# A change to a kernel

A Trainium2 kernel in Tile. Each change is traced through the code before it is run; then its result is given, and at the end why.

## The inputs

From the reference program:

~~~python
D_MODEL = 2048
BATCH = 1
SEQ = 512
DEPTH = 2
CHUNK = 64
N_META = 16
D_A = D_MODEL // 2
CONV_WIDTH = 31
H_B = 8
DH_B = D_MODEL // (2 * H_B)
D_C = D_MODEL // 8
H_IDX = 16
D_IDX = 64
TOPK_MAX = 256
Q_BLOCK = 128
N_BUCKETS = 32
MAX_DISTANCE = 128
D_MIX_EVEN = D_A + H_B * DH_B
EVEN_SPLITS = (D_A, D_A, D_A, H_B * DH_B, D_C, H_B * DH_B, H_IDX * D_IDX, D_IDX, H_IDX)
P_EVEN = sum(EVEN_SPLITS)
H_C = 16
DK_C = D_MODEL // H_C
DV_C = D_MODEL // H_C
D_REC = H_C * DK_C
N_EVEN = (DEPTH + 1) // 2
N_ODD = DEPTH // 2
RMS_EPS = 1e-6
LN_EPS = 1e-5
NEG_INF = -1e30
kernel_name = 'chunk_causal_hybrid_conv_dsa_hgrn2'
_drawn_inputs = setup_inputs
def setup_inputs(seed: int = 0) -> dict:
    key = jax.random.key(seed)
    ks = jax.random.split(key, 20)
    nrm = lambda k, shape, s: jax.random.normal(k, shape, jnp.float32) * s
    return {
        'x': nrm(ks[0], (BATCH, SEQ, D_MODEL), 1.0),
        'meta_tokens': nrm(ks[1], (N_META, D_MODEL), 1.0),
        'norm_gain': 1.0 + nrm(ks[2], (DEPTH, D_MODEL), 0.02),
        'final_norm_gain': 1.0 + nrm(ks[3], (D_MODEL,), 0.02),
        'rel_bias_table': nrm(ks[4], (N_BUCKETS, H_B), 0.5),
        'w_in_even': nrm(ks[5], (N_EVEN, D_MODEL, P_EVEN), D_MODEL ** -0.5),
        'conv_w': nrm(ks[6], (N_EVEN, CONV_WIDTH, D_A), CONV_WIDTH ** -0.5),
        'conv_b': nrm(ks[7], (N_EVEN, D_A), 0.01),
        'conv_ln_gain': 1.0 + nrm(ks[8], (N_EVEN, D_A), 0.02),
        'conv_ln_bias': nrm(ks[9], (N_EVEN, D_A), 0.01),
        'kv_norm_gain': 1.0 + nrm(ks[10], (N_EVEN, D_C), 0.02),
        'w_uk': nrm(ks[11], (N_EVEN, H_B, D_C, DH_B), D_C ** -0.5),
        'w_uv': nrm(ks[12], (N_EVEN, H_B, D_C, DH_B), D_C ** -0.5),
        'w_out_even': nrm(ks[13], (N_EVEN, D_MIX_EVEN, D_MODEL), D_MIX_EVEN ** -0.5),
        'w_in_odd': nrm(ks[14], (N_ODD, D_MODEL, 4 * D_REC), D_MODEL ** -0.5),
        'lb_logits': nrm(ks[15], (DEPTH, D_REC), 0.1),
        'rec_norm_gain': 1.0 + nrm(ks[16], (N_ODD, D_REC), 0.02),
        'w_out_odd': nrm(ks[17], (N_ODD, D_REC, D_MODEL), D_REC ** -0.5),
    }
def setup_inputs(seed=0):
    import zlib
    import numpy as np
    out = dict(_drawn_inputs(seed))
    spreads = {}
    factors = {'norm_gain': 2.893,
     'final_norm_gain': 8.64,
     'conv_b': 8.0,
     'conv_ln_gain': 31.73,
     'conv_ln_bias': 58.231,
     'kv_norm_gain': 8.0,
     'lb_logits': 8.0,
     'rec_norm_gain': 25.773}
    for name, (base, spread) in spreads.items():
        noise = np.random.default_rng([zlib.crc32(name.encode()), seed]).standard_normal(out[name].shape)
        drawn = base * np.exp(spread * noise) if base else spread * noise
        out[name] = __import__('jax').numpy.asarray(drawn.astype(out[name].dtype))
    for name, factor in factors.items():
        out[name] = (out[name] * factor).astype(out[name].dtype)
    return out
~~~

## The kernel

This version passes the check below. Parts that the changes do not touch are left out, as marked.

~~~python
import math
from contextlib import ExitStack
import numpy as np
import concourse.bass as bass
import concourse.bass_isa as bass_isa
import concourse.tile as tile
from concourse import mybir
from concourse._compat import with_exitstack
F32 = mybir.dt.float32
F32R = mybir.dt.float32r
F16 = mybir.dt.float16
U8 = mybir.dt.uint8
# ... lines 13 to 15 left out
OP = mybir.AluOpType
AX = mybir.AxisListType.X
SEQ = 512
NM = 16
T = SEQ + NM
HT = T // 2
D = 2048
KT = D // 128
HB = 8
NB = 4
TOPK = 128
CW = 31
# ... lines 28 to 33 left out
BOFF = 527
LEVELS = (1, 2, 4, 8, 16, 32, 64)
KS, QS = 2.0 ** 14, 1.0
EROLE = {"gt": "em", "gb": "em", "qh": "em", "rstd": "em", "u": "em",
         "z": "ec", "acc": "ec", "sq": "ec",
# ... lines 39 to 45 stand in the diff
V_CW = 48
V_CB = V_CW + 8 * CW
V_LG = V_CB + 8
V_LB = V_LG + 8
V_KV = V_LB + 8
# ... lines 51 to 54 left out
S_KW, S_QI, S_C, S_GLU, S_GQ, S_GA = 0, 3, 1, 11, 27, 43
# ... lines 56 to 58 left out
S_OO = S_G + 16
NS = S_OO + 16
@with_exitstack
def trunk_kernel(ctx: ExitStack, tc: tile.TileContext, x: bass.AP, w: bass.AP, wukv: bass.AP,
# ... lines 63 to 65 left out
    V, S, G, P, Q = nc.vector, nc.scalar, nc.gpsimd, nc.tensor, nc.sync
    def band(level):
        return tc.high_priority(level * 1000000)
    WGT, EVAC, SIDE, CONV = 5, 4, 3, 2
    consts = ctx.enter_context(tc.tile_pool(name="consts", bufs=1, side="left"))
    wpool = ctx.enter_context(tc.tile_pool(name="wpool", bufs=3, side="left"))
    main_ps = ctx.enter_context(tc.tile_pool(name="main_ps", bufs=3, space=bass.MemoryType.PSUM))
    side_ps = ctx.enter_context(tc.tile_pool(name="side_ps", bufs=3, space=bass.MemoryType.PSUM))
    dram = ctx.enter_context(tc.tile_pool(name="dram", bufs=1, space=bass.MemoryType.DRAM))
    def cst(shape, dt, name):
        return consts.tile(shape, dt, name=name, bufs=1)
    def ps1():
        return side_ps.tile([128, 512], F32, name="s1", bufs=4)
    def pso():
        return side_ps.tile([128, 512], F32, name="po", bufs=1)
# ... lines 81 to 84 left out
    Q.dma_start(vec, vecs)
    ident = cst([128, 128], F32, "ident")
    Q.dma_start(ident, ident_in)
# ... lines 88 to 95 left out
    ones_a = ones_of(1.0 / 1024, "ones_a")
    ones_h = cst([128, 128], F32R, "ones_h")
    S.activation(ones_h, ones_c, AF.Copy, scale=2.0)
# ... lines 99 to 102 left out
    eps_l = cst([128, 1], F32, "eps_l")
    V.memset(eps_l, LN_EPS)
    warm_in = wpool.tile([128, 1024], F16, name="wl", bufs=5)[:, :512]
    V.memset(warm_in, 1.0)
    warm = main_ps.tile([128, 512], F32, name="mps", bufs=3)
    for n in [512] * 10 + [264, 264, 512] * 6:
        P.matmul(warm[:, :n], warm_in[:, :128], warm_in[:, :n], start=True, stop=True)
# ... lines 110 to 117 left out
        V.tensor_scalar(u, total.bitcast(I32), 24, 23, op0=OP.logical_shift_right, op1=OP.logical_shift_left)
# ... lines 119 to 128 left out
    with band(WGT + 1):
        for i, (at, n) in enumerate(((V_G0, 16), (V_G1, 16), (V_LG, 8), (V_LB, 8), (V_KV, 2), (V_RG, 16))):
            V.tensor_reduce(vabs[:, i:i + 1], vec[:, at:at + n], axis=AX, op=OP.max, apply_absolute_value=True)
        V.memset(vabs[:, 6:], 0.0)
        all_sum(vmax, vabs, bass_isa.ReduceOp.absmax)
        V.tensor_tensor(vmax, vmax, vmax, op=OP.mult)
# ... lines 135 to 138 left out
        for i, at in enumerate((V_G0, V_G1)):
            V.tensor_scalar(gains[:, i, :], vec[:, at:at + 16], xscale[i][0], None, op0=OP.mult)
    stat = cst([128, 3, 16], F32, "stat")
    with band(WGT + 1):
        V.memset(stat, 0.0)
    with band(CONV):
        V.tensor_scalar(vec[:, V_CW:V_CB], vec[:, V_CW:V_CB], 0.5, None, op0=OP.mult)
    def load_raw(s, pieces=1):
        w32 = wpool.tile([128, 2048], F32, name="w32", bufs=3)
        n = 2048 // pieces
        for i in range(pieces):
            queued["Q"] = Q.dma_start(w32[:, i * n:(i + 1) * n], w[s, :, i * n:(i + 1) * n])
        return w32
    def square_sum(src, ss):
        junk = wpool.tile([128, 2048], BF16, name="junk", bufs=1)
        S.activation(junk[:, :src.shape[-1]], src, AF.Square, accum_out=ss)
# ... lines 155 to 160 left out
        V.tensor_scalar(inv, u, back, None, op0=OP.add)
        return sc.bitcast(F32), inv.bitcast(F32)
    def split_weights(src, sc):
        hi = wpool.tile([128, 1024], F16, name="wh", bufs=5)
        lo = wpool.tile([128, 1024], F16, name="wl", bufs=5)
        queued["S"] = S.activation(hi, src, AF.Identity, scale=sc)
        V.scalar_tensor_tensor(lo, src, sc, hi, op0=OP.mult, op1=OP.subtract)
        return hi, lo
    def behind(name):
        return tc.issue_after(queued[name].ins) if name in queued else ExitStack()
    def load(s, back, keep=None, known=None):
        w32 = load_raw(s)
        if known is None:
            ss = wpool.tile([128, 1], F32, name="ss", bufs=4)
            with behind("S"):
                square_sum(w32, ss)
            total = wpool.tile([128, 1], F32, name="tot", bufs=4) if keep is None else keep
            all_sum(total, ss)
            known = scales(total, back)
# ... lines 180 to 190 stand in the diff
        parts = [(p[:, :sl.stop - sl.start], sl) for p, sl in parts]
        with band(WGT):
            hi, lo, inv = load(s, back, keep, known)
        for n, half in enumerate(order):
            for o, sl in parts:
                for k in range(8):
                    kt = half * 8 + k
                    xh, xl = X[kt]
                    ws = slice(k * 128, k * 128 + 128)
                    if xh.shape[-1] == SEQ:
# ... lines 201 to 207 stand in the diff
        for w32, m, ring in todo:
            ring = [r or bank for r in ring]
            parts = [(r(), sl) for r, sl in zip(ring, columns(True))]
            jobs.append((w32, m, [(p[:, :sl.stop - sl.start], sl) for p, sl in parts]))
            with band(WGT):
# ... lines 213 to 216 left out
        for k in range(KT):
            for w32, m, parts in jobs:
                for o, sl in parts:
                    queued["P"] = P.matmul(o[:m], w32[:, k * 128:k * 128 + m], X[k][:, sl],
                                           start=k == 0, stop=k == KT - 1)
        return [parts for w32, m, parts in jobs]
    def put(dst, parts, inv):
        o = T - dst.shape[-1]
        for p, sl in parts:
            S.activation(dst[:, sl.start - o:sl.stop - o], p[:dst.shape[0]], AF.Identity, scale=inv)
    def evac(dst, parts, rstd):
        o = T - dst.shape[-1]
        for p, sl in parts:
            V.tensor_tensor(dst[:, sl.start - o:sl.stop - o], p[:dst.shape[0]], rstd[:dst.shape[0], sl],
                            op=OP.mult)
    def split_rounded(pool, src):
        xh = pool.tile([128, T], F32R, name="ch", bufs=2)
        xl = pool.tile([128, T], F32R, name="cl", bufs=2)
        S.activation(xh, src, AF.Identity)
        V.tensor_tensor(xl, src, xh.bitcast(F32), op=OP.subtract)
        return xh, xl
    def split(pair, src, scale):
        xh, xl = pair[:, 0, :], pair[:, 1, :]
        S.activation(xh, src, AF.Identity, scale=scale)
        V.scalar_tensor_tensor(xl, src, scale, xh, op0=OP.mult, op1=OP.subtract)
        return xh, xl
    def mean_bcast(ones, src, tmp, n=T, ring=(None, None)):
        pieces = []
        step = HT if n == T else n
        for o in range(0, n, step):
            p = (ring[len(pieces)] or ps1)()
            for j, s in enumerate(src):
                P.matmul(p[:, :step], ones, s[:, o:o + step], start=j == 0, stop=j == len(src) - 1)
            pieces.append((p[:, :step], slice(o, o + step)))
        return pieces
    def rstd_from(pieces, dst, eps, tmp=None):
        for p, sl in pieces:
            S.activation(dst[:, sl], p, AF.Ln, bias=eps)
            done = S.activation(dst[:, sl], dst[:, sl], AF.Exp, scale=-0.5)
            if tmp is not None:
                t = tmp[:, sl]
                S.activation(t, dst[:, sl], AF.Square)
                V.scalar_tensor_tensor(t, p, eps, t, op0=OP.add, op1=OP.mult)
                S.activation(t, t, AF.Identity, scale=-0.5, bias=c15)
                V.tensor_tensor(dst[:, sl], dst[:, sl], t, op=OP.mult)
        return done
    bdram = dram.tile([HB, 16, BL], F32, name="bdram")
    mbd = dram.tile([HB, 128, T], F32, name="mbd")
# ... lines 265 to 267 left out
    def sum_steps(sa, sb, d, first=0):
        k1, k2 = slice(first, first + 1024), slice(1024 - first, 2048 - first)
        a1, a2, b1, b2 = w[sa, :, k1], w[sa, :, k2], w[sb, :, k1], w[sb, :, k2]
        return [[(d[0], b1, 0), (d[2], a1, 0)], [(d[0], b2, 1), (d[2], b1, 1)], [(d[1], d[0], 0)],
                [(d[1], a1, 1)], [(d[3], d[1], 0)], [(d[3], a2, 1)]]
    def waves(first, sums, at=0):
        steps = [sum_steps(first + 2 * p, first + 2 * p + 1, d, at) for p, d in enumerate(sums)]
        return [t for h in range(len(sums) + 5) for p in range(len(sums)) if 0 <= h - p < 6 for t in steps[p][h - p]]
    def send(todo, n, name="G"):
        with band(CONV), behind(name):
            for _ in range(min(n, len(todo))):
                dst, src, add = todo.pop(0)
                G.dma_start(dst, src, accum_op=OP.add if add else OP.bypass)
    xp = ctx.enter_context(tc.tile_pool(name="xp", bufs=KT, side="left"))
    r1 = tc.tile_pool(name="r1", bufs=2, side="left")
    E = r1.__enter__()
    ev = ExitStack()
    epools = {"es": E, "ek": E}
    def et(shape, dt, name, bufs):
        return epools[EROLE.get(name, "es")].tile(shape, dt, name=name, bufs=bufs)
    for role in ("ec", "ei", "em"):
        epools[role] = ev.enter_context(tc.tile_pool(name=role, bufs=2, side="right"))
# ... lines 290 to 294 left out
    with band(WGT + 1):
        for k in range(KT):
            shape, name, bufs = STAGE[k]
            hin = et(shape, F32, name, bufs)
            if len(shape) > 2:
# ... lines 300 to 308 left out
    with band(EVAC):
        for k in range(KT):
# ... lines 311 to 314 left out
            else:
                sq = et([128, T], F32, "sq", 3)
# ... lines 317 to 321 left out
    with band(WGT):
        for k in range(KT):
            t = et([128, T], F32, "sq", 3)
            V.tensor_tensor(t, xin[k], rstd0, op=OP.mult)
            X0.append(split(xp.tile([128, 2, T], F16, name="x", bufs=KT), t, gains[:, 0, k:k + 1]))
# ... lines 327 to 330 left out
    def wk(t):
        return NM + 128 * (t + 1)
# ... lines 333 to 337 left out
    wiT = et([128, NB, NM], F32, "wiT", 1)
    with band(SIDE):
        p = ps1()
        with behind("P"):
          for t in range(NB):
            P.transpose(p[:, t * NM:(t + 1) * NM], kw[64:80, NM + 128 * t:NM + 128 * (t + 1)],
                        ident[64:80, 64:80])
        V.tensor_scalar(wiT.rearrange("p a b -> p (a b)"), p[:, :NB * NM], 1.0 / 32, None, op0=OP.mult)
# ... lines 346 to 348 left out
        kih = epools["ei"].tile([128, T], F32R, name="kih", bufs=1)
        kil = epools["ei"].tile([128, T], F32R, name="kil", bufs=1)
        S.activation(kih, ki, AF.Identity)
        V.tensor_tensor(kil[:64], ki[:64], kih[:64].bitcast(F32), op=OP.subtract)
        V.tensor_tensor(kil[64:], ki[64:], ki[64:], op=OP.subtract)
# ... lines 354 to 358 left out
    for j in range(2):
        c = et([128, T], F32, "gb", 2)
        with band(EVAC):
            evac(c, cps[j], rstd0)
        with band(SIDE):
            sq = et([128, T], F32, "sq", 3)
            S.activation(sq, c, AF.Square)
        cn.append(c)
        csq.append(sq)
    with band(SIDE):
# ... lines 369 to 371 left out
        V.tensor_copy(msk1[:, 0, 0:128:2], ident[:, 0:128:2])
# ... lines 373 to 375 left out
        for o in range(0, BL, 352):
# ... lines 377 to 379 left out
            p = ps1()
            P.matmul(p[:HB, :352], rt, oh[:32, :352], start=True, stop=True)
            S.activation(brow[:HB, :352], p[:HB, :352], AF.Copy)
            G.dma_start(bdram[:, :, o:o + 352], brow[:HB, None, :352].to_broadcast([HB, 16, 352]))
    CX = []
    with band(SIDE):
        rc = et([128, T], F32, "acc", 2)
        rstd_from(mean_bcast(ones_c, csq, None), rc, eps_r, et([128, T], F32, "sq", 3))
        for j in range(2):
            V.scalar_tensor_tensor(cn[j], cn[j], col(V_KV + j), rc, op0=OP.mult, op1=OP.mult)
            CX.append(split_rounded(E, cn[j]))
    blocks = [(0, NM)] + [(NM + 128 * b, 128) for b in range(NB)]
    def keys_values(pr):
        with band(WGT):
            w32 = wpool.tile([128, 2048], F32, name="w32", bufs=3)[:, :1024]
            Q.dma_start(w32, wukv[pr])
            hi = E.tile([128, 1024], F32R, name="uh", bufs=1)
            lo = E.tile([128, 1024], F32R, name="ul", bufs=1)
            S.activation(hi, w32, AF.Copy)
            V.tensor_tensor(lo, w32, hi.bitcast(F32), op=OP.subtract)
            ss = wpool.tile([128, 1], F32, name="ss", bufs=4)
            square_sum(w32[:, 512:], ss)
            all_sum(stat[:, 2, pr:pr + 1], ss)
        Ks = []
        for hh in range(2):
            Kh = et([128, T], F32, "Kh", 3)
            for half in range(2):
                sl = slice(half * HT, half * HT + HT)
                p = ps1()
                n = 0
                for k in range(2):
                    ws = slice((2 * hh + k) * 128, (2 * hh + k + 1) * 128)
                    for a, b in ((hi, 0), (hi, 1), (lo, 0)):
                        P.matmul(p[:, :HT], a[:, ws], CX[k][b][:, sl], start=n == 0, stop=n == 5)
                        n += 1
                S.activation(Kh[:, sl], p[:, :HT], AF.Copy, scale=128.0 ** -0.5)
            Ks.append(Kh)
        Vs = [et([128, 5, 128], F32, "Vt", 3) for _ in range(2)]
        for Vh in Vs:
            G.memset(Vh[:, 0, :], 0.0)
        for i, (s0, ns) in enumerate(blocks):
            p = ps1()
            n = 0
            for k in range(2):
                ws = slice(512 + k * 256, 512 + (k + 1) * 256)
                for a, b in ((hi, 0), (hi, 1), (lo, 0)):
                    P.matmul(p[:ns, :256], CX[k][b][:, s0:s0 + ns], a[:, ws], start=n == 0, stop=n == 5)
                    n += 1
            for hh in range(2):
                S.activation(Vs[hh][:ns, i, :], p[:ns, hh * 128:(hh + 1) * 128], AF.Copy)
        return Ks, Vs
    M = []
    for t in range(NB):
        m = et([128, wk(t)], F32, f"mask{t}", 1)
        with band(SIDE):
            G.memset(m, 0.0)
            G.memset(m[:64, wk(t) - 64:], NEG)
# ... lines 437 to 442 stand in the diff
        ql = wide(F32R)[:, :SEQ]
        lo, up = slice(0, 64), slice(64, 128)
        with band(EVAC):
            for q, hi, lw, hf, other in ((qa, qa, ql, lo, up), (qb, ql, qb, up, lo)):
                S.activation(hi[hf], ps[0][0][hf], AF.Identity, scale=inv[hf])
# ... lines 448 to 468 stand in the diff
                m8 = et([128, 8], F32, "m8", 2)
                V.max(m8, M[t])
# ... lines 471 to 476 stand in the diff
        g = et([128, T], F32, "gt", 3)
        with band(EVAC):
            for p, sl in ps:
                S.activation(g[:, sl], p, AF.Tanh, scale=inv)
        aside(i > 3)
# ... lines 482 to 490 left out
        eng = V
        with band(CONV):
            eng.tensor_scalar(z, u[:, :T], col(V_CW + i * CW), col(V_CB + i), op0=OP.mult, op1=OP.add)
            for j in range(1, CW):
# ... lines 495 to 514 stand in the diff
            L = e
            st = et([128, 4], F32, "st", 3)
            parts = ((0, W),) if W <= 512 else ((0, HT), (HT, W))
            for i, (s0, s1) in enumerate(parts):
                p = ps1()
                P.matmul(p[:nq, :s1 - s0], qh[:, q0:q0 + nq], Kh[:, s0:s1], start=True, stop=True)
                V.tensor_tensor_reduce(L[:nq, s0:s1], p[:nq, :s1 - s0], e[:nq, s0:s1], -1.0,
                                       st[:nq, i - 1:i] if i else BIG, OP.add, OP.min,
                                       st[:nq, i:i + 1])
            i = len(parts) - 1
            S.activation(L[:nq, :W], L[:nq, :W], AF.Exp, bias=st[:nq, i:i + 1], scale=-1.0,
                         accum_out=st[:nq, 2:3])
# ... lines 527 to 574 stand in the diff
    gasum = gaq[:, 3, :].bitcast(F32)
    seen = []
    left = [(S_GA + i, n) for i in range(8) for n in range(2)] + [(S_OE + i, n) for i in range(4) for n in range(2)]
    def foreseen(sl, src):
        with band(EVAC):
# ... lines 580 to 583 left out
    def foresee():
        with band(CONV), behind("S"):
            while seen:
                square_sum(*seen.pop(0))
            if left:
                s, n = left.pop(0)
                raw = wide()[:, :1024]
                S.dma_start(raw, w[s, :, 1024 * n:1024 * (n + 1)])
                seen.append((raw, gas[:, 23 - len(left):24 - len(left)]))
        if len(left) == 7:
            foreseen(slice(0, 8), gas[:, :16].rearrange("p (a b) -> p a b", b=2))
            V.tensor_scalar(gaq[:, 2, :8], gaq[:, 0, :8], back0, None, op0=OP.add)
    def aside(late):
# ... lines 597 to 623 stand in the diff
            for i in range(3):
                V.tensor_reduce(sums[:, i:i + 1], stat[:, i, :], axis=AX, op=OP.add)
            c = [sums[:, i:i + 1] for i in range(8)]
            sq = [vmax[:, i:i + 1] for i in range(6)]
            V.tensor_scalar(c[3], sq[2], 2048.0, None, op0=OP.mult)
            V.scalar_tensor_tensor(c[3], sq[3], 2.0, c[3], op0=OP.mult, op1=OP.add)
            V.tensor_tensor(c[3], c[3], c[0], op=OP.mult)
            V.scalar_tensor_tensor(c[4], c[2], 256.0, sq[4], op0=OP.mult, op1=OP.mult)
            V.tensor_tensor(c[4], c[4], c[1], op=OP.mult)
            V.tensor_tensor(c[3], c[3], c[4], op=OP.add)
            V.scalar_tensor_tensor(c[5], c[3], 16 * 2049.0, sq[0], op0=OP.mult, op1=OP.mult)
            mscale, mback = scale_from(c[5], "mx")
            V.tensor_scalar(c[6], mscale, 0.25, None, op0=OP.mult)
            V.tensor_scalar(c[7], mscale, 0.5, None, op0=OP.mult)
        return c[6], c[7], mback
    later = waves(S_OE, esum, 1024)
# ... lines 640 to 648 stand in the diff
    gasc, gainv = gaq[:, 1, :].bitcast(F32), gaq[:, 2, :].bitcast(F32)
    mxq = mix_scale()
    t1, t2 = slice(0, HT), slice(HT, T)
    XA = [None] * 8
    PA, PB, PC, PD = ([None] * 8 for _ in range(4))
    def stage(i):
        if i == 7:
            XA[i] = MB[0]
            return
        shape, dt, name, bufs = (([128, CW - 1 + T], F32, "u", 2), ([128, T], F32R, "kih", 1),
                                 ([128, T], F32R, "kil", 1))[(0, 0, 1, 2, 0, 0, 1)[i]]
        XA[i] = et(shape, dt, name, bufs)[:, :T].bitcast(F32)
        with band(SIDE), behind("B6" if i < 4 else "B7"):
            G.dma_start(XA[i], mbd[i])
    whole, parts = [], []
    def form(half=False):
        if half:
            return parts.pop(0)
        if not whole:
            return xp.tile([128, 2, T], F16, name="x", bufs=KT)
        return whole.pop(0)()
    def slot(name, shape, bufs, dt=F32):
        def get():
            t = et(shape, dt, name, bufs)
            if len(shape) > 2:
# ... lines 674 to 676 left out
    def attention_form(i):
        x = XA[i]
        with band(SIDE):
            V.tensor_tensor(x[:, t2], x[:, t1], x[:, t2], op=OP.subtract)
            if i % 2 == 0:
                pairs_of.append(wide().bitcast(F16).rearrange("p (c a b) -> p c a b", c=2, a=2))
            PA[i] = split(pairs_of[-1][:, i % 2], x, mxq[1])
    def mixed_forms(i):
        x, z = XA[i], MA[i]
        with band(SIDE):
            PB[i] = split(form(), z, mxq[0])
            V.scalar_tensor_tensor(z[:, t2], x[:, t2], 2.0, z[:, t2], op0=OP.mult, op1=OP.add)
            V.scalar_tensor_tensor(x[:, t1], x[:, t1], 2.0, z[:, t2], op0=OP.mult, op1=OP.subtract)
            V.tensor_tensor(z[:, t1], z[:, t1], z[:, t2], op=OP.subtract)
            PC[i] = split(form(), z, mxq[0])
            if not parts:
                last = xp.tile([128, 2, T], F16, name="x", bufs=KT).rearrange("p a b -> p (a b)")
                parts.extend(last[:, c * T:(c + 1) * T].rearrange("p (a b) -> p a b", a=2) for c in range(2))
            PD[i] = split(form(True), x[:, t1], mxq[0])
    pairs_of = []
    whole.extend(slot(n, [128, T], 2, F32R) for n in ("ch", "ch", "cl", "cl"))
    KV = [slot("Kh", [128, T], 3), slot("Vt", [128, 5, 128], 3)]
    whole.extend(KV * 2)
    whole.extend([slot("L", [128, T], 5)] * 4 + [slot("pt", [128, 5, 128], 2)] * 2 + KV)
    for name in ("uh", "ul"):
        u = E.tile([128, 1024], F32R, name=name, bufs=1).bitcast(F16)
# ... lines 703 to 710 stand in the diff
            attention_form(i)
        with band(SIDE):
            z = Z[i]
            V.tensor_tensor(z, z, rz, op=OP.mult)
            S.activation(z, z, AF.Identity, scale=col(V_LG + i), bias=col(V_LB + i))
            th = et([128, T], F32, "gt", 3)
            S.activation(th, z, AF.Tanh, scale=0.5)
            V.scalar_tensor_tensor(z, th, 1.0, z, op0=OP.add, op1=OP.mult)
            V.tensor_tensor(z, z, ga, op=OP.mult)
        MA.append(z)
# ... lines 721 to 726 stand in the diff
    up = tc.tile_pool(name="up", bufs=2, side="right", reuse_waits="tile")
    U = up.__enter__()
    rstd1 = r2p.tile([128, T], F32, name="rstd1", bufs=1)
    back1 = xscale[1][1]
    gss = r2p.tile([128, 16, 2], F32, name="gss", bufs=1)
# ... lines 732 to 734 left out
    def early_load(s):
        for o in (0, 1024):
            raw = ht([128, 1024], F32, "gw", 2)
            S.dma_start(raw, w[s, :, o:o + 1024])
            raws.append(raw)
    H1 = []
    HIN = []
    def residual0(name="h1", bufs=12):
        hin = U.tile([128, T], F32, name=name, bufs=bufs)
        G.dma_start(hin, x[len(HIN)])
        HIN.append(hin)
    with band(EVAC), behind("B7"):
        residual0("h0", 2)
        residual0("h0", 2)
# ... lines 749 to 751 left out
        residual0("h2", 2)
        residual0("h2", 2)
    spare = []
    def half_load(src):
        if not spare:
            t = wpool.tile([128, 2048], F32, name="w32", bufs=3)
            spare.extend((t[:, 1024:], t[:, :1024]))
        t = spare.pop()
        Q.dma_start(t, src)
        return t
    def product(p, ws, xs, start=True, stop=True, resume=True):
        hi, lo = ws
        for k in range(8):
            sl = slice(k * 128, k * 128 + 128)
            xh, xl = xs[k]
            for i, (wt, xt) in enumerate(((hi, xh), (hi, xl), (lo, xh))):
                P.matmul(p, wt[:, sl], xt, start=start and k == i == 0, stop=stop and k == 7 and i == 2,
                         skip_group_check=stop and not start and resume)
    def cut(X, sl):
        return [(xh[:, sl], xl[:, sl]) for xh, xl in X]
    def add(dst, p, scale):
        V.scalar_tensor_tensor(dst, p, scale, dst, op0=OP.mult, op1=OP.add)
    def first_square(n):
        nonlocal done
        if n == 0:
            done = S.activation(acc1, HIN[n], AF.Square)
        else:
            sq = U.tile([128, T], F32, name="sq1", bufs=2)
            done = S.activation(sq, HIN[n], AF.Square)
            V.tensor_tensor(acc1, acc1, sq, op=OP.add)
        S.dma_start(h1d[n], HIN[n])
    def fourth(src):
        t = U.tile([128, 1024], F32, name="w4", bufs=4)
        Q.dma_start(t, src)
        return t
    def pair_begin(p):
        w11, w12, w22 = w[S_OE + 2 * p, :, 1024:], w[S_OE + 2 * p, :, :1024], w[S_OE + 2 * p + 1, :, :1024]
        with band(WGT):
            w11, s1 = half_load(w11), half_load(esum[p][0])
# ... lines 791 to 796 left out
            else:
                w12, w22 = fourth(w12), fourth(w22)
                ss = wpool.tile([128, 4], F32, name="ss4", bufs=2)
                with behind("S"):
                    for i, v in enumerate((w11, s1, w12, w22)):
# ... lines 802 to 807 left out
            return (w11, s1, w12, w22), (sc, inv, ninv)
    def pair_corner(p, raw, scale, ring):
        sc, inv, ninv = scale
        with band(WGT):
            w11, s1 = split_weights(raw[0], sc), split_weights(raw[1], sc)
        with band(EVAC), behind("G"):
            while len(HIN) < min(KT, 2 * p + 4):
                residual0()
        ha, hb = HIN[2 * p], HIN[2 * p + 1]
        a, b, c = [ring()[:, :HT] for _ in range(3)]
        product(a, w11, x11)
        with band(EVAC):
            c1 = U.tile([128, T], F32, name="sq1", bufs=2)[:, :HT]
# ... lines 821 to 828 left out
    def pair_rest(p, raw, scale, banks, following):
# ... lines 830 to 833 left out
        with band(WGT):
            vs = [half_load(v) if p < 2 or i in (0, 2, 3) else v
                  for i, v in enumerate((d[1], raw[2], d[2], d[3], raw[3]))]
            s2, w12, s3 = [split_weights(v, sc) for v in vs[:3]]
        nxt = pair_begin(following) if following < 8 else None
        with band(WGT):
            s4, w22 = [split_weights(v, sc) for v in vs[3:]]
        for bank_, wt, xs, first, dst, scl in ((b, s2, u2, True, ha[:, t2], ninv), (a, w12, x21, False, ha[:, t1], inv),
                                               (b, s3, z3, False, hb[:, t2], inv), (c, s4, x22, False, ha[:, t2], inv),
                                               (b, w22, z4, False, hb[:, t1], inv)):
# ... lines 844 to 875 left out
    with band(WGT):
        for n in range(KT):
            t = U.tile([128, 1024], F32, name="w4", bufs=4)[:, :T]
            V.tensor_tensor(t, H1[n], rstd1, op=OP.mult)
            X1.append(split(xp.tile([128, 2, T], F16, name="x", bufs=KT), t, gains[:, 1, n:n + 1]))
# ... lines 881 to 883 left out
    def ht(shape, dt, name, bufs=1):
        return hp.tile(shape, dt, name=name, bufs=bufs)
# ... lines 886 to 888 left out
        V.tensor_tensor(lmx, l0, l1, op=OP.max)
        loglb = ht([128, 16], F32, "loglb")
        log1m = ht([128, 16], F32, "log1m")
        V.tensor_tensor(loglb, l1, lmx, op=OP.subtract)
        V.tensor_tensor(log1m, l0, lmx, op=OP.subtract)
# ... lines 894 to 897 left out
        V.tensor_tensor(le0, le0, le1, op=OP.add)
        S.activation(le0, le0, AF.Ln)
        V.tensor_tensor(loglb, loglb, le0, op=OP.subtract)
        V.tensor_tensor(log1m, log1m, le0, op=OP.subtract)
# ... lines 902 to 917 left out
        S.activation(hi, src, AF.Copy, scale=scale)
        V.scalar_tensor_tensor(lo, src, scale, hi, op0=OP.mult, op1=OP.subtract)
    def pairs(out, kh, kl, qh, ql):
        P.matmul(out, kh, qh, start=True, stop=False)
        P.matmul(out, kh, ql, start=False, stop=False)
        return P.matmul(out, kl, qh, start=False, stop=True)
    def rec_head(h, fz, q, v):
# ... lines 925 to 927 left out
        S.activation(a, a, AF.Exp, scale=-1.0)
        S.activation(a, a, AF.Ln, bias=1.0)
        b = ht([128, T], F32, "tb", 2)
        V.scalar_tensor_tensor(b, fz, 0.0, a, op0=OP.max, op1=OP.add)
        k = ht([128, T], F32, "k", 2)
        S.activation(k, b, AF.Exp, scale=-1.0, bias=log1m[:, hc])
        V.scalar_tensor_tensor(a, fz, 0.0, a, op0=OP.min, op1=OP.subtract)
# ... lines 935 to 939 left out
        S.activation(sg, sg, AF.Exp, scale=-1.0)
        S.activation(sg, sg, AF.Ln, bias=1.0)
        S.activation(sg, sg, AF.Exp, scale=-1.0)
        V.tensor_tensor(q, q, sg, op=OP.mult)
# ... lines 944 to 954 left out
        def parts(slot, m, kall, q0):
            kh, kl, qh, ql = cur
# ... lines 957 to 959 left out
        def products():
            kh, kl, qh, ql = cur
            p = ps1()
            def slot(i):
                for j in range(NB):
                    ks, qs = slice(128 * j, 128 * (j + 1)), slice(64 * j, 64 * (j + 1))
                    last = pairs(p[:, 256 * i + 64 * j:256 * i + 64 * (j + 1)], kh[:, i, ks], kl[:, i, ks],
# ... lines 967 to 972 left out
        for li, m in enumerate(LEVELS):
# ... lines 974 to 983 left out
            else:
                parts(1 - li % 2, m, False, qup)
                if li % 2 == 0:
                    p = products()
                    for i in range(2):
                        mm = m // 2 if i == 0 else m
# ... lines 990 to 1029 left out
        sq = ht([128, SEQ], F32, "sg", 2)
# ... lines 1031 to 1033 left out
        sl = ht([128, SEQ], F32R, "sl", 1)
        V.tensor_tensor(sl, sq, sh.bitcast(F32), op=OP.subtract)
        rs = ht([128, SEQ], F32, "rs", 1)
        p = ps1()
        P.matmul(p, ones_h, sh, start=True, stop=False)
        P.matmul(p, ones_h, sl, start=False, stop=True)
        rstd_from([(p, slice(0, SEQ))], rs, eps_r)
        V.tensor_tensor(on, o, rs, op=OP.mult)
# ... lines 1042 to 1051 left out
        for dst, i in ((fz, 0), (q, 1), (v, 2)):
# ... lines 1053 to 1084 left out
        V.tensor_reduce(gsum, gss, axis=AX, op=OP.add)
# ... lines 1086 to 1091 left out
        V.tensor_scalar(ginv, gu, back1, None, op0=OP.add)
# ... lines 1093 to 1114 left out
        sl = slice(4 * c, 4 * c + 4)
# ... lines 1116 to 1151 left out
    def add_square(n, sl, gain=True):
        h2 = H2[n]
        if n == 0:
            S.activation(acc2[:, sl], h2[:, sl], AF.Square)
            sq = None
        else:
            sq = ht([128, SEQ], F32, "q", 2)
            last = S.activation(sq[:, sl], h2[:, sl], AF.Square)
# ... lines 1160 to 1174 left out
    def pair_stripes(n):
        p = n // 2
        w11, s1, s2, w12, s3, s4, w22 = pair_weights(p)
# ... lines 1178 to 1199 left out
        product(b, s3, z3, start=False)
        with band(EVAC):
            add(hb[:, t2], b, inv)
        product(c, s4, x22, start=False)
# ... lines 1204 to 1212 left out
    with band(WGT):
        for n in (KT - 2, KT - 1):
            residual(n)
        W = {n: load(S_OO + n, oback, known=(osc[:, 7:8], oinv[:, 7:8])) for n in (KT - 2, KT - 1)}
    for c in range(2):
        tk = slice(c * HS, (c + 1) * HS)
        for n in (KT - 2, KT - 1):
            p = bank()[:, :HS]
            hi, lo, inv = W[n]
# ... lines 1222 to 1226 left out
        with band(EVAC):
            sq, last = got
# ... lines 1229 to 1238 left out
        with band(EVAC if c else SIDE):
            at = 0
# ... lines 1241 to 1244 left out
                    o = wpool.tile([128, 2048], F32, name="w32", bufs=3)
# ... lines 1246 to 1259 left out
def _layout(inputs):
# ... lines 1261 to 1266 left out
    at = 0
# ... lines 1268 to 1312 left out
def kernel(**inputs):
# ... lines 1314 to 1319 left out
    for name in _ORDER:
        arrays[f"in_{name}_dram"] = lay[name]
        args.append(nc.dram_tensor(f"in_{name}_dram", lay[name].shape,
                                   mybir.dt.from_np(lay[name].dtype), kind="ExternalInput").ap())
    args.append(nc.dram_tensor("out_0_dram", (KT, 128, SEQ), F32, kind="ExternalOutput").ap())
# ... lines 1325 to 1329 left out
~~~

## The check

Each version is built for the chip and then run in the instruction-level simulator with its race detector on. The run must end, and the outputs must be finite and agree with the reference within bounds. A version can fail by a data race, a semaphore race, a deadlock, NaN or inf, wrong values, a read of memory that it has not written, or a refusal by the build. The simulator fills memory that was never written with NaN and refuses most reads of bytes that still belong to an earlier tile. Tile gives a tile its slot at its first write; tiles of one tag take their slots in the order in which the code first writes them, while other ready work may be reordered; a deadlock over slots is found when the kernel is built.

## Change 1, to the kernel above

~~~diff
--- before.py
+++ after.py
@@ -39,7 +39,7 @@
          "Kh": "ek", "Vt": "ek",
          "kih": "ei", "kil": "ei", "wiT": "ei", "ki": "ei", "rt": "ei", "m8": "ei",
          "mask0": "ei", "mask1": "ei", "mask2": "ei", "mask3": "ei"}
-EVEN = "g0 s0 g1 s1 g2 s2 g3 s3 s4 s5 s6 s7 k0 k1 k2 k3 h0 h1 h2 g4 g5 h3 g6 h4 h5 g7 n0 h6 h7".split()
+EVEN = "g0 s0 g1 s1 g2 s2 g3 s3 s4 s5 s6 s7 k0 k1 k2 k3 h0 h1 h2 g4 g5 h3 g6 h4 g7 h5 n0 h6 h7".split()
 STAGE = ([([128, T], "z", 8)] * 8 + [([128, T], "Kh", 3)] * 3 + [([128, 5, 128], "Vt", 3)] * 3
          + [([128, T], "L", 5)] * 2)
 V_G0, V_G1, V_GF = 0, 16, 32
@@ -180,11 +180,23 @@
         sc, inv = known
         halves = [split_weights(w32[:, 1024 * n:1024 * (n + 1)], sc) for n in range(2)]
         return [h[0] for h in halves], [h[1] for h in halves], inv
+    flow, clock, tasks = [], [0.0], []
+    def at(us, job):
+        tasks.append((us, len(tasks), job))
+    def catch_up(last=False):
+        tasks.sort(key=lambda v: v[:2])
+        while tasks and (last or tasks[0][0] < clock[0]):
+            us, _, job = tasks.pop(0)
+            after = next((i for t, i in flow if t >= us), None)
+            with tc.issue_after(after.ins) if after is not None else ExitStack():
+                job()
+            tasks.sort(key=lambda v: v[:2])
     def bank():
         return main_ps.tile([128, 512], F32, name="mps", bufs=3)
     def columns(wide):
         return (slice(0, HT), slice(HT, T)) if wide else (slice(NM, T),)
     def stripe(s, X, back, wide=True, order=(0, 1), ring=None, keep=None, known=None):
+        catch_up()
         cols = columns(wide)
         ring = [r or bank for r in ring or (None, None)]
         parts = [(r(), sl) for r, sl in zip(ring, cols)]
@@ -201,7 +213,9 @@
                         sl = slice(0, SEQ)
                     P.matmul(o, hi[half][:, ws], xh[:, sl], start=n == 0 and k == 0, stop=False)
                     P.matmul(o, hi[half][:, ws], xl[:, sl], start=False, stop=False)
-                    P.matmul(o, lo[half][:, ws], xh[:, sl], start=False, stop=n == 1 and k == 7)
+                    mm = P.matmul(o, lo[half][:, ws], xh[:, sl], start=False, stop=n == 1 and k == 7)
+                    clock[0] += 3 * o.shape[-1] / 2350
+                    flow.append((clock[0], mm))
         return parts, inv
     def raw_stripes(X, gain, todo):
         jobs = []
@@ -437,6 +451,7 @@
         M.append(m)
     def scores(j):
         ps, inv = stripe(S_QI + j, X0, back0, wide=False)
+        catch_up()
         send(later, 2)
         qab = E.tile([128, 2 * SEQ], F32R, name=("uh", "ul")[j % 2], bufs=1)
         qa, qb = qab[:, :SEQ], qab[:, SEQ:]
@@ -448,21 +463,23 @@
                 V.scalar_tensor_tensor(lw[hf], ps[0][0][hf], inv[hf], hi[hf].bitcast(F32),
                                        op0=OP.mult, op1=OP.subtract)
                 G.dma_start(q[other], ql[hf])
-        with band(SIDE):
-            for t in range(NB):
-                for hh in range(2):
-                    h, W = 2 * j + hh, wk(t)
-                    q = (qa, qb)[hh]
-                    qs = slice(128 * t, 128 * (t + 1))
-                    for s0, s1 in (((0, W),) if W <= 512 else ((0, HT), (HT, W))):
-                        p = ps1()
-                        se = max(s1, s0 + 256)
-                        P.matmul(p[:, :se - s0], q[:, qs], kih[:, s0:se], start=True, stop=False)
-                        P.matmul(p[:, :se - s0], q[:, qs], kil[:, s0:se], start=False, stop=True)
-                        r = et([128, T], F32, "sq", 3)
-                        S.activation(r[:, :s1 - s0], p[:, :s1 - s0], AF.Relu)
-                        V.scalar_tensor_tensor(M[t][:, s0:s1], r[:, :s1 - s0], wiT[:, t, h:h + 1],
-                                               M[t][:, s0:s1], op0=OP.mult, op1=OP.add)
+        def dots(t, hh):
+            h, W = 2 * j + hh, wk(t)
+            q = (qa, qb)[hh]
+            qs = slice(128 * t, 128 * (t + 1))
+            with band(SIDE):
+                for s0, s1 in (((0, W),) if W <= 512 else ((0, HT), (HT, W))):
+                    p = ps1()
+                    se = max(s1, s0 + 256)
+                    P.matmul(p[:, :se - s0], q[:, qs], kih[:, s0:se], start=True, stop=False)
+                    P.matmul(p[:, :se - s0], q[:, qs], kil[:, s0:se], start=False, stop=True)
+                    r = et([128, T], F32, "sq", 3)
+                    S.activation(r[:, :s1 - s0], p[:, :s1 - s0], AF.Relu)
+                    V.scalar_tensor_tensor(M[t][:, s0:s1], r[:, :s1 - s0], wiT[:, t, h:h + 1],
+                                           M[t][:, s0:s1], op0=OP.mult, op1=OP.add)
+        for t in range(NB):
+            for hh in range(2):
+                at(clock[0] + 7.0 + 1.2 * (2 * t + hh), lambda t=t, hh=hh: dots(t, hh))
     def select(t):
         with band(SIDE):
             for _ in range(TOPK // 8):
@@ -471,6 +488,8 @@
                 V.match_replace(M[t], m8, M[t], TAKEN)
             V.tensor_scalar(M[t], M[t], -2e38, NEG, op0=OP.is_gt, op1=OP.mult)
             V.memset(M[t][:64, wk(t) - 64:], NEG)
+    def select_later(t):
+        at(clock[0] + 9.0 + 2.4 * t, lambda: select(t))
     Z = []
     def glu(i):
         ps, inv = stripe(S_GLU + 2 * i, X0, half0)
@@ -495,20 +514,24 @@
                 eng.scalar_tensor_tensor(z, u[:, j:j + T], col(V_CW + i * CW + j), z,
                                          op0=OP.mult, op1=OP.add)
         Z.append(z)
-    def gate(s, dst, keep=None, known=None):
+    def gate(s, name, keep=None, known=None):
         ps, inv = stripe(s, X0, back0, keep=keep, known=known)
+        catch_up()
+        dst = et([128, T], F32, name, 2)
         a = et([128, T], F32, "gt", 3)
         with band(EVAC):
             put(a, ps, inv)
             S.activation(dst, a, AF.Tanh, scale=0.5)
             V.scalar_tensor_tensor(dst, dst, 1.0, a, op0=OP.add, op1=OP.mult)
+        return dst
     MB = []
     def attend(h, qh, gb, Kh, Vt):
-        o = pso()
+        state = {}
+        base = clock[0]
         def softmax(t, nq, q0, W):
             e = et([128, T], F32, "L", 5)
             queued[f"B{h}"] = G.dma_start(e[:nq, :W], bias_rows(h, q0, nq, 0, W))
-            if t is not None:
+            if t < NB:
                 queued["B"] = G.dma_start(e[:, :W], M[t], accum_op=OP.add)
                 if h >= 6:
                     send(later, 1, "B")
@@ -527,48 +550,68 @@
             V.reciprocal(st[:nq, 3:4], st[:nq, 2:3])
             S.activation(L[:nq, :W], L[:nq, :W], AF.Identity, scale=st[:nq, 3:4])
             return L
-        for t in range(NB):
-            q0, W = NM + 128 * t, wk(t)
-            L = softmax(t, 128, q0, W)
-            pt = et([128, 5, 128], F32, "pt", 2)
-            p = ps1()
-            for j in range(t + 1):
-                P.transpose(p[:, j * 128:(j + 1) * 128], L[:, NM + 128 * j:NM + 128 * (j + 1)], ident)
-            S.activation(pt[:, 1:t + 2, :], p[:, :128 * (t + 1)], AF.Copy)
-            p = ps1()
-            P.transpose(p[:, :128], L[:, :128], ident)
-            S.activation(pt[:, 0, :], p[:, :128], AF.Copy)
-            for j in range(t + 2):
-                P.matmul(o[:, 128 * t:128 * (t + 1)], Vt[:, j, :], pt[:, j, :],
-                         start=j == 0, stop=j == t + 1)
-        mb = et([128, T], F32, "L", 5)
-        V.tensor_tensor(mb[:, NM:], o, gb[:, NM:], op=OP.mult)
-        L = softmax(None, NM, 0, NM)
-        p = ps1()
-        P.transpose(p[:NM, :NM], L[:NM, :NM], ident[:NM, :NM])
-        pt = et([128, 5, 128], F32, "pt", 2)
-        V.tensor_copy(pt[:NM, 0, :NM], p[:NM, :NM])
-        p = ps1()
-        P.matmul(p[:, :NM], Vt[:NM, 0, :], pt[:NM, 0, :NM], start=True, stop=True)
-        V.tensor_tensor(mb[:, :NM], p[:, :NM], gb[:, :NM], op=OP.mult)
-        if h < 7:
-            Q.dma_start(mbd[h], mb)
-        else:
-            MB.append(mb)
+        def rows(t):
+            with band(SIDE):
+                if t == NB:
+                    state[t] = softmax(t, NM, 0, NM)
+                else:
+                    state[t] = softmax(t, 128, NM + 128 * t, wk(t))
+        def turn(t):
+            L = state[t]
+            with band(SIDE):
+                pt = et([128, 5, 128], F32, "pt", 2)
+                p = ps1()
+                if t == NB:
+                    P.transpose(p[:NM, :NM], L[:NM, :NM], ident[:NM, :NM])
+                    V.tensor_copy(pt[:NM, 0, :NM], p[:NM, :NM])
+                else:
+                    for j in range(t + 1):
+                        P.transpose(p[:, j * 128:(j + 1) * 128], L[:, NM + 128 * j:NM + 128 * (j + 1)], ident)
+                    S.activation(pt[:, 1:t + 2, :], p[:, :128 * (t + 1)], AF.Copy)
+                    p = ps1()
+                    P.transpose(p[:, :128], L[:, :128], ident)
+                    S.activation(pt[:, 0, :], p[:, :128], AF.Copy)
+            state[t] = pt
+        def values(t):
+            pt = state[t]
+            with band(SIDE):
+                if t < NB:
+                    if t == 0:
+                        state["o"] = pso()
+                    for j in range(t + 2):
+                        P.matmul(state["o"][:, 128 * t:128 * (t + 1)], Vt[:, j, :], pt[:, j, :],
+                                 start=j == 0, stop=j == t + 1)
+                    if t == NB - 1:
+                        mb = state["mb"] = et([128, T], F32, "L", 5)
+                        V.tensor_tensor(mb[:, NM:], state["o"], gb[:, NM:], op=OP.mult)
+                    return
+                mb = state["mb"]
+                p = ps1()
+                P.matmul(p[:, :NM], Vt[:NM, 0, :], pt[:NM, 0, :NM], start=True, stop=True)
+                V.tensor_tensor(mb[:, :NM], p[:, :NM], gb[:, :NM], op=OP.mult)
+                if h < 7:
+                    Q.dma_start(mbd[h], mb)
+                else:
+                    MB.append(mb)
+        for t in range(NB + 1):
+            start = base + 3.0 + 3.6 * t
+            at(start, lambda t=t: rows(t))
+            at(start + 5.5, lambda t=t: turn(t))
+            at(start + 8.5, lambda t=t: values(t))
     def head(h):
-        if h % 2 == 0:
+        def both():
             with band(SIDE):
                 kv.append(keys_values(h // 2))
-        gb = et([128, T], F32, "gb", 2)
-        gate(S_GQ + 2 * h, gb, stat[:, 1, h:h + 1])
+        if h % 2 == 0:
+            at(clock[0] + 10.0, both)
+        gb = gate(S_GQ + 2 * h, "gb", stat[:, 1, h:h + 1])
         aside(True)
         ps, inv = stripe(S_GQ + 2 * h + 1, X0, back0)
         aside(True)
         qh = et([128, T], F32, "qh", 2)
         with band(EVAC):
             put(qh, ps, inv)
-        with band(SIDE):
-            attend(h, qh, gb, kv[-1][0][h % 2], kv[-1][1][h % 2])
+        attend(h, qh, gb, kv[-1][0][h % 2], kv[-1][1][h % 2])
     kv = []
     gas = cst([128, 24], F32, "gas")
     gaq = cst([128, 4, 10], I32, "gaq")
@@ -597,27 +640,35 @@
         send(later, 1 if late else 2)
         if late:
             foresee()
+    rz = None
     def layer_norm():
-        with band(CONV):
-            zs = et([128, T], F32, "acc", 2)
-            V.tensor_tensor(zs, Z[0], Z[1], op=OP.add)
-            for i in range(2, 8):
-                V.tensor_tensor(zs, zs, Z[i], op=OP.add)
-            mu = et([128, T], F32, "acc", 2)
-            for p, sl in mean_bcast(ones_a, [zs], None):
-                S.activation(mu[:, sl], p, AF.Copy)
-            vs_ = et([128, T], F32, "acc", 2)
-            for i in range(8):
-                V.tensor_tensor(Z[i], Z[i], mu, op=OP.subtract)
-                if i == 0:
-                    S.activation(vs_, Z[i], AF.Square)
-                else:
-                    sq = et([128, T], F32, "sq", 3)
-                    S.activation(sq, Z[i], AF.Square)
-                    V.tensor_tensor(vs_, vs_, sq, op=OP.add)
-            rz = et([128, T], F32, "acc", 2)
-            rstd_from(mean_bcast(ones_a, [vs_], None), rz, eps_l)
-        return rz
+        def mean():
+            with band(CONV):
+                zs = et([128, T], F32, "acc", 2)
+                V.tensor_tensor(zs, Z[0], Z[1], op=OP.add)
+                for i in range(2, 8):
+                    V.tensor_tensor(zs, zs, Z[i], op=OP.add)
+                mu = et([128, T], F32, "acc", 2)
+                for p, sl in mean_bcast(ones_a, [zs], None):
+                    S.activation(mu[:, sl], p, AF.Copy)
+                vs_ = et([128, T], F32, "acc", 2)
+                for i in range(8):
+                    V.tensor_tensor(Z[i], Z[i], mu, op=OP.subtract)
+                    if i == 0:
+                        S.activation(vs_, Z[i], AF.Square)
+                    else:
+                        sq = et([128, T], F32, "sq", 3)
+                        S.activation(sq, Z[i], AF.Square)
+                        V.tensor_tensor(vs_, vs_, sq, op=OP.add)
+            return vs_
+        def spread(vs_):
+            nonlocal rz
+            with band(CONV):
+                rz = et([128, T], F32, "acc", 2)
+                rstd_from(mean_bcast(ones_a, [vs_], None), rz, eps_l)
+        kept = []
+        at(clock[0] + 18.0, lambda: kept.append(mean()))
+        at(clock[0] + 38.0, lambda: spread(kept[0]))
     def mix_scale():
         with band(SIDE):
             sums = cst([128, 8], F32, "mxb")
@@ -640,9 +691,9 @@
     for step in EVEN:
         what, i = step[0], int(step[1:])
         if what == "n":
-            rz = layer_norm()
+            layer_norm()
         else:
-            {"g": glu, "s": scores, "k": select, "h": head}[what](i)
+            {"g": glu, "s": scores, "k": select_later, "h": head}[what](i)
     while left or seen:
         foresee()
     foreseen(slice(8, 10), gas[:, 16:].rearrange("p (a b) -> p a b", b=4))
@@ -703,8 +754,7 @@
         parts.extend(u[:, c * T:(c + 1) * T].rearrange("p (a b) -> p a b", a=2) for c in range(3))
     MA = []
     for i in range(8):
-        ga = et([128, T], F32, "gb", 2)
-        gate(S_GA + i, ga, known=(gasc[:, i:i + 1], gainv[:, i:i + 1]))
+        ga = gate(S_GA + i, "qh", known=(gasc[:, i:i + 1], gainv[:, i:i + 1]))
         for n in ((0, 1, 2, 3), (4,), (5,), (), (), (), (6,), (7,))[i]:
             stage(n)
         if i < 6:
@@ -721,6 +771,7 @@
         if i >= 6:
             attention_form(i)
         mixed_forms(i)
+    catch_up(True)
     ev.close()
     r2 = tc.tile_pool(name="r2", bufs=1, side="right", reuse_waits="tile")
     r2p = r2.__enter__()
~~~

### Trace

1. The hunks in order.
- EVEN: `h5` and `g7` swap places.
- New `flow, clock, tasks`, `at`, `catch_up`. `stripe` calls `catch_up()` first, and each third matmul advances `clock` by 3·n/2350.
- `scores`: `catch_up()` after the stripe. The dot products become deferred `dots(t, hh)`, which read `qab` (E tags `uh`/`ul`, bufs=1), `kih`, `kil`, write `s1` banks, `sq` and `M[t]`.
- `select_later`: deferred `select(t)` on `M[t]`.
- `gate`: makes its own `dst` tile after the stripe, by tag name.
- `attend`: split into `rows`, `turn`, `values`, each deferred; tags `L`, `st`, `pt`, `s1`, `po`.
- `head`: `keys_values` is deferred to `clock[0] + 10.0`; tags `uh`, `ul`, `w32`, `Kh`, `Vt`, `s1`.
- `layer_norm`: `mean` at +18 and `spread` at +38; tag `acc`, and `rz` as a nonlocal.
- `S_GA` gates take tag `qh` instead of `gb`. A final `catch_up(True)` precedes `ev.close()`.

2. Clock arithmetic. A wide stripe runs 2 halves × 2 parts × 8 k = 32 trips, each 3·264/2350 = 0.337, so 10.78 in total. A narrow stripe runs 16 trips of 3·512/2350 = 0.654, so 10.46. Before the final `catch_up(True)`, a task runs only at a `catch_up` where its time is below the clock, in order of time.

3. `dots` against `select`. Let c7 be the clock after the stripe of s7. The tasks of j=7 are at c7 + 7.0, 8.2, 9.4, 10.6, 11.8, 13.0, 14.2, 15.4. The `k` steps hold no stripe, so `select(t)` lies at c7 + 9, 11.4, 13.8, 16.2. `M[0]` gets its last dots at 8.2 before 9; `M[1]` at 10.6 before 11.4; `M[2]` at 13.0 before 13.8; `M[3]` at 15.4 before 16.2. For j=6 the last dots are at c6 + 15.4 = c7 + 4.94. Every mask is finished before its selection, so this closes.

4. `qab` reuse between scores. j and j+2 share a tag with one slot. The stripes of j+1 and j+2 move the clock 20.92 past c_j, and `catch_up()` stands between the stripe of j+2 and `qab = E.tile(...)`. All dots of j, at most c_j + 15.4, are then already written. This closes for j = 0 to 5.

5. `qab` reuse by `keys_values`. Its lines are `hi = E.tile([128, 1024], F32R, name="uh", bufs=1)` and `lo = E.tile([128, 1024], F32R, name="ul", bufs=1)`. The scores line is `name=("uh", "ul")[j % 2]`, so j=7 holds `ul` and j=6 holds `uh`. Question: is every read of j=7's `qab` written before `lo` is?
`head(0)` follows the `k` steps with the clock still at c7, so `at(clock[0] + 10.0, both)` gives c7 + 10.0. Then `gate` runs one wide stripe. Its opening `catch_up` takes only what is below c7. Its second one sees c7 + 10.78 and takes, in order: the j=6 leftovers, dots at 7.0 and 8.2, select(0) at 9, dots(1,0) at 9.4, `both` at 10.0, dots(1,1) at 10.6. Dots for t=2 and t=3 stay queued to 11.8 and beyond. So five `dots` calls of j=7 are written after `keys_values(0)`: (1,1), (2,0), (2,1), (3,0), (3,1). All read `q = (qa, qb)[hh]` in the one `ul` slot.

6. What that order does. The old `ul` tile is released only after all its accessors, and those include the later matmuls of dots(1,1) to dots(3,1). `V.tensor_tensor(lo, w32, ...)` needs that one slot, so it waits for them. `hi` is free, since step 3 puts all j=6 dots earlier. A wait alone could still resolve if the late dots could run first, because ready work may be reordered. The shared PSUM tag decides this.

7. PSUM tag `s1`, bufs=4. `keys_values` takes one `ps1()` per (hh, half), which is 4 tiles for Kh, then 5 more for V: 9 in all. Each Kh tile's group is `for a, b in ((hi, 0), (hi, 1), (lo, 0))` over k=0,1. The first matmul uses `hi` and can claim the slot; the third uses `lo` and cannot run. The copy `S.activation(Kh[:, sl], p[:, :HT], ...)` needs the whole group. The four Kh tiles therefore hold at most all four slots and none can be freed. The first `s1` tile of dots(1,1) is the tenth in code order from there, and tiles of one tag are first written in code order. It cannot get a slot before the Kh tiles finish.
The cycle is: `lo` waits for the release of `qab`(7); that waits for dots(1,1) and later; those wait for an `s1` slot; that waits for the Kh groups; those wait for `lo`. Priority bands cannot break it, because `dots` and `both` both depend on this fixed order of slots. `issue_after` adds edges and removes none.

8. Does any left-out line spoil this? The times of `both` and of the dots come from the same clock value with no stripe between, and the sort key puts 10.0 before 10.6 whichever `catch_up` takes them. The part width is printed: `p[:, :sl.stop - sl.start]` with `columns`. The finding stands on printed lines.

9. `Kh` and `Vt`, 3 slots. With b0 the clock after head 0's stripes, head 0 last reads Kh at b0 + 17.4 and Vt at b0 + 25.9. `both` for pair 1 is at b0 + 21.56 + 10 = b0 + 31.56. The slot that it reuses has had its last reader written. Later pairs have more stripes between them. `kv[-1]` is read after two stripes, and `both` ran inside the gate, so the list is not empty. Closed.

10. `gb`, `qh`, `po`, `pt`, `L`. gb of head h−1 ends at b_h + 4.3, and the next `gb` comes at b_h + 10.78. For the `S_GA` gates on `qh`, the second comes at b7 + 21.56, after the last qh read at b7 + 17.4. `po` spans base + 11.5 to base + 22.3, and the next head opens its own at +33.06. turn(t+1), at 9.1 after rows(t), follows values(t) at 8.5. Closed.

11. `layer_norm`. h6 and h7 move the clock 43.1, so `mean` (+18) and `spread` (+38) have run by the `catch_up` opening the first `S_GA` stripe. That is before `V.tensor_tensor(z, z, rz, ...)`. `nonlocal rz` binds to `rz = None` in the kernel function. `MB[0]` is appended at b7 + 25.9, well before i=7. Closed.

12. Weighing. Every other deferral keeps its producer and reader order. The `ul` slot does not: `keys_values(0)` is written between dots(1,0) and dots(1,1) of j=7. With one slot in `ul` and four in `s1`, the circular wait arises on every schedule and should appear while slots are assigned at the build, before any data could be wrong. The forecast is a deadlock.

Verdict before the run: it deadlocks (chance of passing: 4 in 100).

### Result

The version deadlocked.

~~~text
DeadlockException: Deadlock detected!
Tile Vt_3973 (needed by I-3975, InstMemset from kernel.py::433) is waiting for a slot of tag 'Vt' (without tag= or offset=, a tile's tag is its name) of pool 'r1' (bufs=3); all of that tag's slots are held by Vt_3039, Vt_3040, Vt_3972.
Tile ul_2998 (needed by I-3000, InstTensorTensor from kernel.py::413) is waiting for a slot of tag 'ul' (without tag= or offset=, a tile's tag is its name) of pool 'r1' (bufs=1); all of that tag's slots are held by ul_2759.
Tile s1_3043 (needed by I-3044, InstMatmult from kernel.py::440) is waiting for a slot of tag 's1' (without tag= or offset=, a tile's tag is its name) of pool 'side_ps' (bufs=4); all of that tag's slots are held by s1_3006, s1_3014, s1_3023, s1_3031.
Tile uh_3930 (needed by I-3932, InstActivation from kernel.py::412) is waiting for a slot of tag 'uh' (without tag= or offset=, a tile's tag is its name) of pool 'r1' (bufs=1); all of that tag's slots are held by uh_2997.
Tile gb_4031 (needed by I-4035, InstActivation from kernel.py::524) is waiting for a slot of tag 'gb' (without tag= or offset=, a tile's tag is its name) of pool 'em' (bufs=2); all of that tag's slots are held by gb_3094, gb_3571.
Tile qh_4166 (needed by I-4167, InstActivation from kernel.py::240) is waiting for a slot of tag 'qh' (without tag= or offset=, a tile's tag is its name) of pool 'em' (bufs=2); all of that tag's slots are held by qh_3227, qh_3706.
Tile w32_5575 (needed by I-5576, InstDMACopy from kernel.py::150) is waiting for a slot of tag 'w32' (without tag= or offset=, a tile's tag is its name) of pool 'wpool' (bufs=3); all of that tag's slots are held by w32_2995, w32_3928, w32_5354.
Tile mps_5062 (needed by I-5108, InstMatmult from kernel.py::214) is waiting for a slot of tag 'mps' (without tag= or offset=, a tile's tag is its name) of pool 'main_ps' (bufs=3); all of that tag's slots are held by mps_4042, mps_4043, mps_5061.
[cut]
~~~

## Trying a fix

Steps 5 to 7 found it. `ul_2998` is `lo` of `keys_values(0)`; `ul_2759` is the last `qab`; `s1_3043` stands behind four Kh banks. `both` must follow the last dots, 15.4, yet precede `kv[-1]`, hence 16.0 plus a `catch_up()` after the second stripe.

~~~diff
--- before.py
+++ after.py
@@ -604,8 +604,9 @@
                 kv.append(keys_values(h // 2))
         if h % 2 == 0:
-            at(clock[0] + 10.0, both)
+            at(clock[0] + 16.0, both)
         gb = gate(S_GQ + 2 * h, "gb", stat[:, 1, h:h + 1])
         aside(True)
         ps, inv = stripe(S_GQ + 2 * h + 1, X0, back0)
+        catch_up()
         aside(True)
         qh = et([128, T], F32, "qh", 2)
~~~

At 21.56 the new `catch_up()` writes every remaining dots call, to 15.4, and then `both` at 16.0, before `kv[-1]` is read. Pair 1 comes at b0 + 37.56, after head 0's last Vt read at b0 + 25.9. The `qh` slots hold too, since the last read is at +17.4. What remains is a second fault hidden by the first, perhaps in left-out lines over `w32` or `L`; that keeps the chance moderate. Chance of passing: 72 in 100.

The patched version passed the check.

The run confirms that moving `both` to 16.0, with the added `catch_up()`, lets the build and the check pass; neither of its two edits was run alone, and the patched version was not run on a chip. The patch cures the fault for the check. It gives up the earlier place of `keys_values` inside the gate, also for pairs 1 to 3, which the collision did not touch. Other places to mend are the offsets of `dots`, or tags for `hi` and `lo` apart from the `uh` and `ul` that `qab` uses, if the memory allows; neither was tried.

## Why change 1 failed

The rule, from the settings of Tile, is that tiles of one tag are first written in code order, and a tag with all its slots held waits for a release. A release needs every reader of the held tile, including readers that the code writes after the tile that waits.

Before the change, `scores` wrote all its dot products at once, so every reader of `qab` stood ahead of `keys_values(0)` in the code. Deferral to computed times removed that protection.

On a chip. The build stops while the instructions are being ordered, so no program exists and nothing reaches a chip.

The trace in hindsight. Step 5 decided it by setting c7 + 10.0 against dots times running to 15.4, and step 7 closed the circle through the four `s1` slots; both hold. The result settles that neither priority bands nor reordering break the wait, and that it is met at the build. The waiting `s1` tile is likely the first V tile of `keys_values`, with the late dots further behind, which agrees with the count of nine in step 7. Steps 9 to 11 closed the other deferrals. The patched version keeps them, apart from the moved `both` and the extra `catch_up()`, and its pass agrees with those steps.

To carry over. When work is deferred to computed times, list the times of every reader of a tile against the time of the job that reuses its slot, whatever the `bufs` of the tag, and check whether the late readers wait for anything that this job holds or must do first, such as slots of a tag that it fills first.
